# Pool mixing, latent attention, gated attention and feed-forward residual blocks

A Trainium2 kernel in raw Bass, and a series of changes to it. Each change is traced through the code, then its result is given.

The weights arrive as a stream of 209 tiles: the sync engine loads each into one of two `raw` slots, ACT makes `w_hi`, GpSimd makes `w_lo`, and PE consumes them from a ring of four. Activations are likewise split into high and low parts, and `three` adds three matmuls per product into PSUM banks. DVE evacuates the banks, takes score maxima, normalises softmax rows and forms the low parts, while ACT does exponentials, square roots, gates and the high parts. Attention runs as a pipeline over 16 latent heads and then 8 decayed heads, with slots chosen by parity. Order between engines comes from counted semaphores, and DVE also waits on its own increments, as in `settle`.

## The inputs

The reference program's inputs, by name, type and shape:

~~~text
x: float32 [1, 512, 1024]
positions: int32 [1, 512]
pool_norm: float32 [1, 1024]
pool_w_in: float32 [1, 1024, 4096]
pool_w_group: float32 [1, 4, 512, 512]
pool_scale: float32 [1, 2048]
pool_w_out: float32 [1, 2048, 1024]
mla_norm: float32 [1, 1024]
mla_w_in: float32 [1, 1024, 2752]
mla_q_norm: float32 [1, 384]
mla_w_q_b: float32 [1, 384, 3072]
mla_kv_norm: float32 [1, 256]
mla_w_kv_b: float32 [1, 256, 4096]
mla_w_out: float32 [1, 2048, 1024]
final_norm: float32 [1024]
mix_norm_g_2: float32 [1, 1024]
w_in_2: float32 [1, 1024, 2568]
b_f_2: float32 [1, 8]
sgu_ln_g_2: float32 [1, 512]
sgu_ln_b_2: float32 [1, 512]
w_s_2: float32 [1, 8, 128, 128]
b_s_2: float32 [1, 8, 128]
out_norm_g_2: float32 [1, 1024]
w_out_2: float32 [1, 1024, 1024]
ffn_norm_g_2: float32 [1, 1024]
w_gate_up_2: float32 [1, 1024, 5632]
w_down_2: float32 [1, 2816, 1024]
final_norm_g_2: float32 [1024]
~~~

## The kernel

This version passes the check below. Parts that the changes do not touch are left out, as marked.

~~~python
from contextlib import ExitStack
import numpy as np
import concourse.bass as bass
from concourse import mybir
P = 128
S = 512
NB = S // P
D = 1024
DC = D // P
POOL_W = 2048
WINDOWS = (2, 4, 8, 16)
PAD = max(WINDOWS)
PC = POOL_W // P
PG = PC // len(WINDOWS)
HEADS, NOPE, ROPE, VD = 16, 128, 64, 128
HALF = ROPE // 2
QC, KC = 384 // P, 256 // P
LC = QC + KC
MLA_SCALE = float(NOPE + ROPE) ** -0.5
GH = P // HALF
GROUPS = HEADS // GH
FOX_HEADS, FOX_D = 8, 64
FOX_PAIRS = FOX_HEADS // 2
D_ATTN = FOX_HEADS * FOX_D
SGU_G, SGU_D = 8, 64
D_SGU = SGU_G * SGU_D
AC = D_ATTN // P
SC = D_SGU // P
SGU_HALF = 64
FF = 2816
FC = FF // P
EPS = 1e-6
MASKED = -1e30
ROW = [P * b * (b + 1) // 2 for b in range(NB + 1)]
COLUMN = [sum(S - P * c for c in range(b)) for b in range(NB + 1)]
SCORE_BANK = (0, 0, 1, 2)
SCORE_AT = (0, P, 0, 0)
TWO_PI = 6.283185307179586
TWO_PI_PARTS = (6.28125, 0.0019340515136718750, 1.2556659146e-06)
ROUNDER = 12582912.0
COLUMN_SIZES = (("pool_norm", DC), ("pool_scale", PC), ("mla_norm", DC), ("q_norm", QC), ("kv_norm", KC),
                ("final_norm", DC), ("mix_norm", DC), ("out_norm", DC), ("ffn_norm", DC),
                ("final_norm_2", DC), ("b_s", SGU_G), ("inv_freq", 1), ("rope_sign", 1))
COLUMNS = {name: sum(n for _, n in COLUMN_SIZES[:i]) for i, (name, _) in enumerate(COLUMN_SIZES)}
N_COLUMNS = sum(n for _, n in COLUMN_SIZES)
TILE_SIZES = (("pool_u", PC), ("pool_z", PC), ("pool_group", PC * PG // 8), ("pool_out", PC), ("mla_in", LC + 2 + PC),
              ("heads", 5 * GROUPS), ("mla_out", PC), ("mix_qk", 8), ("mix_v", 4), ("mix_z", 8),
              ("mix_out", DC), ("ffn_up", 2 * FC), ("ffn_down", FC))
TILE = {name: sum(n for _, n in TILE_SIZES[:i]) for i, (name, _) in enumerate(TILE_SIZES)}
N_TILES = sum(n for _, n in TILE_SIZES)
RING = 4
RAW = 2
AHEAD = RING - 1
def sweep(engine, n, tail=0):
    turns = (n - tail) // RING
    for j in range(min(RING, n)):
        yield 0, j
    done = min(RING, n)
    if turns > 2:
        with engine.Fori(1, turns) as turn:
            for j in range(RING):
                yield turn, j
        done = turns * RING
    for unit in range(done, n):
        yield 0, unit
def starts(turn, j, n):
    return isinstance(turn, int) and j < n
class NormSemaphores:
    def __init__(self, sem, stage):
        self.x_ready = sem(f"{stage}_x_ready") if stage != "pool" else None
        self.xg_hi = sem(f"{stage}_xg_hi") if stage != "final" else None
        self.xg_lo = sem(f"{stage}_xg_lo") if stage != "final" else None
        self.squared = sem(f"{stage}_squared")
        self.summed = sem(f"{stage}_summed")
        self.mean = sem(f"{stage}_mean")
        self.prepared = sem(f"{stage}_prepared")
        self.inv = sem(f"{stage}_inv")
class HeadSemaphores:
    def __init__(self, sem, kind):
        self.scores = sem(f"{kind}_scores")
        self.peaks = sem(f"{kind}_peaks")
        self.exped = sem(f"{kind}_exped")
        self.transposed = sem(f"{kind}_transposed")
        self.prob_t_hi = sem(f"{kind}_prob_t_hi")
        self.prob_t_lo = sem(f"{kind}_prob_t_lo")
        self.weighted = sem(f"{kind}_weighted")
        self.out = sem(f"{kind}_out")
def build(nc, x_in, stream, columns, counts_in, positions, rows_in, w_s, w_f, spill, out):
    f32, f32r, i32 = mybir.dt.float32, mybir.dt.float32r, mybir.dt.int32
    ACT = mybir.ActivationFunctionType
    ALU = mybir.AluOpType
    X = mybir.AxisListType.X
    ctx = ExitStack()
    with ctx:
        def sem(name):
            return ctx.enter_context(nc.semaphore(name))
        def sb(name, shape, dtype=f32):
            return ctx.enter_context(nc.sbuf_tensor(name, shape, dtype))
        def place(kib, name, shape, dtype=f32):
            with ExitStack() as s:
                if kib:
                    s.enter_context(nc.sbuf_tensor(f"below_{name}", [P, int(kib * 256)], f32))
                return s.enter_context(nc.sbuf_tensor(name, shape, dtype))
        def plain(ap):
            return ap.bitcast(f32)
        raw = sb("raw", [P, RAW, 1024])
# ... lines 107 to 189 left out
        bank = [ctx.enter_context(nc.psum_tensor(f"bank{b}", [P, S], f32)) for b in range(8)]
        MEAN_BANK = 7
        def col(name, k=0):
            at = COLUMNS[name] + k
            return cols[:, at:at + 1]
        tile_loaded = [sem(f"tile_loaded_{i}") for i in range(RAW)]
        tile_hi, tile_lo, tile_used = sem("tile_hi"), sem("tile_lo"), sem("tile_used")
        cols_in, small_in, ln_in = sem("cols_in"), sem("small_in"), sem("ln_in")
        patterns, made = sem("patterns"), sem("made")
        x_loaded = [sem(f"x_loaded_{i}") for i in range(4)]
        norm = {n: NormSemaphores(sem, n) for n in ("pool", "mla", "mix", "ffn", "final")}
        steps = sem("dve_steps")
        asteps = sem("act_steps")
        in_evac, pooled_ready = sem("in_evac"), sem("pooled_ready")
        pooled_hi_done, pooled_lo_done = sem("pooled_hi_done"), sem("pooled_lo_done")
        z_silu = sem("z_silu")
        half_tile = sem("half_tile")
        y_ready = sem("y_ready")
        y_hi_done, y_lo_done = sem("y_hi_done"), sem("y_lo_done")
        Y_BEFORE = {"pool_out": 0, "mla_out": PC}
        bank_done = {n: sem(f"{n}_bank_done") for n in ("pool_out", "mla_out", "mix_out", "ffn_down")}
        pos_in, angle_ready, table_done = sem("pos_in"), sem("angle_ready"), sem("table_done")
        mla_evac, lat_squared, lat_summed = sem("mla_evac"), sem("lat_squared"), sem("lat_summed")
        lat_mean, lat_prepared, lat_inv = sem("lat_mean"), sem("lat_prepared"), sem("lat_inv")
        lat_ready, lat_hi_done, lat_lo_done = sem("lat_ready"), sem("lat_hi_done"), sem("lat_lo_done")
        rope_k_ready, rope_k_hi_done, rope_k_lo_done = sem("rope_k_ready"), sem("rope_k_hi_done"), sem("rope_k_lo_done")
        mz_silu = sem("mz_silu")
        x_spilled, x_back = sem("x_spilled"), sem("x_back")
        unit_done, unit_hi, unit_evac = sem("unit_done"), sem("unit_hi"), sem("unit_evac")
        turned, turned_hi_done, turned_lo_done, rope_q_in = sem("turned"), sem("turned_hi_done"), sem("turned_lo_done"), sem("rope_q_in")
        mla, fox = HeadSemaphores(sem, "mla_head"), HeadSemaphores(sem, "fox_head")
        probs = sem("mla_head_probs")
        qk_ready, qk_hi, qk_lo = sem("qk_ready"), sem("qk_hi"), sem("qk_lo")
        inv_t_sum, inv_t_ready = sem("inv_t_sum"), sem("inv_t_ready")
        token_summed, fv_hi_done, fv_lo_done = sem("token_summed"), sem("fv_hi_done"), sem("fv_lo_done")
        f_summed, gate_abs_ready, gate_log, log_f_ready = sem("f_summed"), sem("gate_abs_ready"), sem("gate_log"), sem("log_f_ready")
        c_summed, c_hi_done, c_ready, decay_in = sem("c_summed"), sem("c_hi_done"), sem("c_ready"), sem("decay_in")
        inv_both, decay_ones = sem("inv_both"), sem("decay_ones")
        z_gelu = sem("z_gelu")
        ln_prepared, ln_rstd, zvn_ready, zvn_hi_done, zvn_lo_done = (sem(n) for n in ("ln_prepared", "ln_rstd", "zvn_ready", "zvn_hi_done", "zvn_lo_done"))
# ... lines 230 to 235 left out
        UNITS = []
# ... lines 237 to 242 left out
        UNIT = {u: i for i, u in enumerate(UNITS)}
        def ends_tile(u):
            kind, g, j = u
            return kind == "rope" or (kind == "q" and j >= 2) or (kind == "v" and j == NB - 1)
        def unit_tile(u):
            kind, g, j = u
            return TILE["heads"] + 5 * g + (GH if kind == "v" else j)
        def wait_unit(engine, u):
            if ends_tile(u):
                engine.wait_ge(tile_used, unit_tile(u) + 1)
            else:
                engine.wait_ge(unit_done, sum(not ends_tile(o) for o in UNITS[:UNIT[u] + 1]))
        def hi_units(u):
            return sum(o[0] != "rope" for o in UNITS[:UNIT[u] + 1])
        block = ctx.enter_context(nc.Block())
        @block.sync
        def _(sp):
            for i in range(4):
                sp.dma_start(x[:, 2 * i:2 * i + 2, :], x_in[:, 2 * i:2 * i + 2, :]).then_inc(x_loaded[i], 16)
                if i == 0:
                    sp.dma_start(raw[:, 0, :], stream[0]).then_inc(tile_loaded[0], 16)
                if i == 3:
                    sp.dma_start(raw[:, 1, :], stream[1]).then_inc(tile_loaded[1], 16)
            for turn, j in sweep(sp, N_TILES):
                if not starts(turn, j, RAW):
                    sp.wait_ge(tile_lo, turn * RING + (j - RAW + 1))
                    sp.dma_start(raw[:, j % RAW, :], stream[turn * RING + j]).then_inc(tile_loaded[j % RAW], 16)
        @block.gpsimd
        def _(pool):
            pool.memset(ident[:], 0.0).then_inc(patterns, 1)
            pool.memset(mask[:], 0.0).then_inc(patterns, 1)
            pool.memset(upper[:], 1.0).then_inc(patterns, 1)
            pool.wait_ge(patterns, 3)
            pool.affine_select(out=ident[:], in_=ident[:], compare_op=ALU.not_equal, fill=1.0, base=0,
                               pattern=[[-1, P]], channel_multiplier=1).then_inc(patterns, 1)
            pool.affine_select(out=mask[:], in_=mask[:], compare_op=ALU.is_ge, fill=MASKED, base=0,
                               pattern=[[-1, P]], channel_multiplier=1).then_inc(patterns, 1)
            pool.affine_select(out=upper[:], in_=upper[:], compare_op=ALU.is_ge, fill=0.0, base=0,
                               pattern=[[1, P]], channel_multiplier=-1).then_inc(patterns, 1)
            for turn, j in sweep(pool, N_TILES):
                pool.wait_ge(tile_hi, turn * RING + (j + 1))
                pool.tensor_tensor(w_lo[:, j % RING, :], raw[:, j % RAW, :], plain(w_hi[:, j % RING, :]),
                                   ALU.subtract).then_inc(tile_lo, 1)
        @block.scalar
        def _(act):
            own = [0]
            def settle(instruction):
                own[0] += 1
                instruction.then_inc(asteps, 1)
                act.wait_ge(asteps, own[0])
            def split_tile(stage, turn, j):
                t = TILE[stage] + j + AHEAD
                if isinstance(turn, int) and t >= N_TILES:
                    return
                act.wait_ge(tile_loaded[t % RAW], turn * (16 * RING // RAW) + 16 * (t // RAW + 1))
                if not starts(turn, t, RING):
                    act.wait_ge(tile_used, turn * RING + (t - RING + 1))
                act.activation(w_hi[:, t % RING, :], raw[:, t % RAW, :], ACT.Copy).then_inc(tile_hi, 1)
            def norm_in(n, xg, sq, sqsum, gain, loaded=None):
                for k in range(DC):
                    if loaded:
                        act.wait_ge(loaded[k // 2], 16)
                    else:
                        act.wait_ge(n.x_ready, k + 1)
                    act.activation(xg[:, k, :], x[:, k, :], ACT.Copy, scale=gain(k)).then_inc(n.xg_hi, 1)
                    if k >= 3:
                        act.wait_ge(n.summed, k - 2)
                    act.activation(sq[:, k % 2, :] if k else sqsum[:], x[:, k, :], ACT.Square).then_inc(n.squared, 1)
            def norm_root(n):
                act.wait_ge(n.prepared, 1)
                act.activation(inv[:], mean_sq[:], ACT.Sqrt).then_inc(n.inv, 1)
# ... lines 314 to 342 left out
                def chunk_hi(turn, k):
                    act.wait_ge(ready, turn * RING + (k + 1))
                    if not starts(turn, k, RING):
                        act.wait_ge(tile_used, turn * RING + (TILE[stage] + k - RING + 1))
                    index = turn * RING + k
                    act.activation(y_hi[:, k % RING, :], z[:, index, :], ACT.Copy).then_inc(y_hi_done, 1)
# ... lines 349 to 359 left out
            def before_pool_out():
                act.wait_ge(tile_used, TILE["pool_out"])
                act.dma_start(pos_i[:], positions).then_inc(pos_in, 16)
# ... lines 363 to 387 left out
            act.activation(z[:, PC - 1, :], z[:, PC - 1, :], ACT.Silu).then_inc(mz_silu, 1)
            def unit_high(u):
                kind, g, j = u
                if kind == "v":
                    if u == ("v", 0, 0):
                        act.wait_ge(x_spilled, 16)
                    target = v_hi
                else:
                    target = k_hi if kind == "k" else q_hi
                wait_unit(act, u)
                act.activation(target[:, j, :], bank[6 + UNIT[u] % 2][:], ACT.Copy).then_inc(unit_hi, 1)
            def prepare(g, j):
                split_tile("heads", 0, 5 * g + j)
                unit_high(("k", g, j))
                unit_high(("q", g, j))
            def turn_split(g):
                act.wait_ge(turned, 2 * g + 2)
                if g:
                    act.wait_ge(rope_q_in, 256 * g)
                for i, t in enumerate((turned_1, turned_2)):
                    act.activation(turned_hi[:, i, :], t[:], ACT.Copy).then_inc(turned_hi_done, 1)
            def rope_rows(g):
                act.wait_ge(turned_lo_done, 2 * g + 2)
                for part, source in enumerate((turned_hi, turned_lo)):
                    for i in range(2):
                        at = HALF * (2 * part + i)
                        for h in range(GH):
                            act.dma_start(plain(rope_q[at:at + HALF, g % 2, h, :]),
                                          plain(source[HALF * h:HALF * h + HALF, i, :])).then_inc(rope_q_in, 16)
            def values_high(g):
                split_tile("heads", 0, 5 * g + GH)
                for b in range(NB):
                    unit_high(("v", g, b))
            def exps(s, h, target, scale):
                for b in range(NB):
                    act.wait_ge(s.peaks, 3 * h + SCORE_BANK[b] + 1)
                    if b == 0 and h:
                        act.wait_ge(s.transposed, NB * h)
                    n = P * (b + 1)
                    act.activation(target[:, ROW[b]:ROW[b + 1]], bank[SCORE_BANK[b]][:, SCORE_AT[b]:SCORE_AT[b] + n],
                                   ACT.Exp, bias=neg_peak[:, h % 2, b:b + 1], scale=scale,
                                   accum_out=row_sum[:, h % 2, b:b + 1]).then_inc(s.exped, 1)
            def transposed_high(s, h, target):
                if h:
                    act.wait_ge(s.weighted, h)
                for b in range(NB):
                    act.wait_ge(s.transposed, NB * h + b + 1)
                    act.activation(target[:, COLUMN[b]:COLUMN[b + 1]], bank[3 + b % 2][:, 0:S - P * b],
                                   ACT.Copy).then_inc(s.prob_t_hi, 1)
            for j in range(GH):
                prepare(0, j)
                if j == 2:
                    turn_split(0)
            rope_rows(0)
            values_high(0)
            exps(mla, 0, prob, MLA_SCALE)
            for h in range(HEADS):
                g, j = h // GH + 1, h % GH
                if g < GROUPS and j == 2:
                    rope_rows(g)
                transposed_high(mla, h, prob_t_hi)
                if h + 1 < HEADS:
                    exps(mla, h + 1, prob, MLA_SCALE)
                if g < GROUPS:
                    prepare(g, j)
                    if j == 1:
                        turn_split(g)
                    if j == GH - 1:
                        values_high(g)
            def before_mla_out():
                act.wait_ge(mla.weighted, HEADS)
                act.dma_start(x[:], spill).then_inc(x_back, 16)
            out_split("mla_out", mla.out, before_mla_out)
# ... lines 461 to 463 left out
            for k in range(DC):
                act.wait_ge(n.x_ready, k + 1)
                act.activation(mix_xg_hi[:, k, :], x[:, k, :], ACT.Copy, scale=gain12[:, k:k + 1]).then_inc(n.xg_hi, 1)
                if k >= 3:
                    act.wait_ge(n.summed, 2 * (k - 2))
                act.activation(mix_sq[:, k % 2, 0, :] if k else mix_sqsum[:, 0, :], x[:, k, :], ACT.Square).then_inc(n.squared, 1)
                act.activation(mix_sq[:, k % 2, 1, :] if k else mix_sqsum[:, 1, :], x[:, k, :], ACT.Square,
                               scale=col("final_norm", k)).then_inc(n.squared, 1)
            act.wait_ge(n.summed, 2 * (DC - 1))
            act.dma_start(ws_raw[:], w_s).then_inc(ws_in, 16)
            for u in range(8):
                split_tile("mix_qk", 0, u)
                if u == 0:
                    act.wait_ge(n.prepared, 1)
                    act.activation(inv_1[:], mean_sq[:], ACT.Sqrt).then_inc(n.inv, 1)
                    act.wait_ge(n.prepared, 2)
                    act.activation(inv[:], mean_sq[:], ACT.Sqrt).then_inc(n.inv, 1)
                else:
# ... lines 482 to 552 left out
            def act_high(turn, n):
                index = turn * 2 + n
                act.wait_ge(act_ready, index + 1)
                act.activation(act_hi[:, index, :], up[:, n % 2, :], ACT.Copy).then_inc(act_hi_done, 1)
# ... lines 557 to 581 left out
        def _(dve):
            own = [0]
            def settle(instruction):
                own[0] += 1
                instruction.then_inc(steps, 1)
                dve.wait_ge(steps, own[0])
            def norm_chunk(n, k, xg_hi, xg_lo, gain, pairs):
                dve.wait_ge(n.xg_hi, k + 1)
                dve.scalar_tensor_tensor(xg_lo[:, k, :], x[:, k, :], gain(k), plain(xg_hi[:, k, :]),
                                         ALU.mult, ALU.subtract).then_inc(n.xg_lo, 1)
                if k:
                    dve.wait_ge(n.squared, len(pairs) * (k + 1))
                    if k >= 2:
                        dve.wait_ge(n.summed, len(pairs) * (k - 1))
                    for total, square in pairs:
                        dve.tensor_tensor(total, total, square(k), ALU.add).then_inc(n.summed, 1)
            def norm_mean(n, b, source_scale=1.0 / D):
                dve.wait_ge(n.mean, 1)
                settle(dve.tensor_scalar(mean_sq[:], b[:], source_scale, EPS, ALU.mult, ALU.add))
                dve.reciprocal(mean_sq[:], mean_sq[:]).then_inc(n.prepared, 1)
            def take_bank(stage, n, k):
                if k < DC - 1:
                    dve.wait_ge(bank_done[stage], k + 1)
                else:
                    dve.wait_ge(tile_used, TILE[stage] + dict(TILE_SIZES)[stage])
                dve.tensor_tensor(x[:, k, :], bank[k][:], x[:, k, :], ALU.add).then_inc(n.x_ready, 1)
            def residual(stage, name, xg_hi, xg_lo, sq, sqsum, gain):
                n = norm[name]
                for k in range(DC + 1):
                    if k < DC:
                        take_bank(stage, n, k)
                    if k:
                        norm_chunk(n, k - 1, xg_hi, xg_lo, gain, [(sqsum[:], lambda c: sq[:, c % 2, :])])
            def out_low(stage):
                for turn, j in sweep(dve, PC):
                    dve.wait_ge(y_hi_done, turn * RING + (Y_BEFORE[stage] + j + 1))
                    index = turn * RING + j
                    dve.tensor_tensor(y_lo[:, j % RING, :], z[:, index, :], plain(y_hi[:, j % RING, :]),
                                      ALU.subtract).then_inc(y_lo_done, 1)
                    if stage == "pool_out" and isinstance(turn, int) and j == 3:
                        rope_angles()
# ... lines 623 to 651 left out
            settle(dve.tensor_copy(w_f_hi[:], w_f_raw[:]))
            dve.tensor_tensor(w_f_lo[:], w_f_raw[:], plain(w_f_hi[:]), ALU.subtract).then_inc(made, 1)
            for i in range(2):
                settle(dve.memset(u_pad[:, i, 0:PAD], 0.0))
            dve.wait_ge(n.inv, 1)
            def pooled_low(c):
                dve.wait_ge(pooled_hi_done, c + 1)
                dve.tensor_tensor(pooled_lo[:, c, :], pooled[:, c % 2, :], plain(pooled_hi[:, c, :]),
                                  ALU.subtract).then_inc(pooled_lo_done, 1)
            for c in range(PC):
                window = WINDOWS[c // PG]
                u = u_pad[:, c % 2, :]
                dve.wait_ge(tile_used, TILE["pool_u"] + c + 1)
                dve.tensor_tensor(u[:, PAD:], bank[c % 4][:], inv[:], ALU.mult).then_inc(in_evac, 1)
                dve.wait_ge(in_evac, c + 1)
                total, reach, spare = u, 1, (sum_a, sum_b)
                while reach < window:
                    target = spare[0]
                    settle(dve.tensor_tensor(target[:, 2 * reach:], total[:, 2 * reach:], total[:, reach:PAD + S - reach], ALU.add))
                    total, reach, spare = target, 2 * reach, spare[::-1]
                if c >= 2:
                    pooled_low(c - 2)
                    dve.wait_ge(pooled_lo_done, c - 1)
                dst = pooled[:, c % 2, :]
                edge = window - 1
                other = spare[0]
                dve.scalar_tensor_tensor(dst[:, edge:], total[:, PAD + edge:], 1.0 / window, u[:, PAD + edge:],
                                         ALU.mult, ALU.subtract)
                settle(dve.tensor_tensor(other[:, 0:edge], total[:, PAD:PAD + edge], counts[:, 0:edge], ALU.mult))
                dve.tensor_tensor(dst[:, 0:edge], other[:, 0:edge], u[:, PAD:PAD + edge], ALU.subtract).then_inc(pooled_ready, 1)
            for c in range(PC):
                dve.wait_ge(tile_used, TILE["pool_z"] + c + 1)
                dve.tensor_tensor(z[:, c, :], bank[c % 4][:], inv[:], ALU.mult).then_inc(in_evac, 1)
                if c < 2:
                    pooled_low(PC - 2 + c)
            for c in range(PC):
                if c % 2:
                    dve.wait_ge(tile_used, TILE["pool_group"] + c // 2 + 1)
                else:
                    dve.wait_ge(half_tile, c // 2 + 1)
# ... lines 692 to 696 left out
            norm_mean(norm["mla"], bank[MEAN_BANK])
            dve.wait_ge(norm["mla"].inv, 1)
            for u in range(LC + 2 + PC):
                dve.wait_ge(tile_used, TILE["mla_in"] + u + 1)
                source = bank[u % 4][:]
                if u < LC:
                    dve.tensor_tensor(lat[:, u, :], source, inv[:], ALU.mult).then_inc(mla_evac, 1)
                elif u == LC:
                    dve.wait_ge(table_done, 2)
                    dve.tensor_tensor(rope_a[:], source, cos[:], ALU.mult).then_inc(mla_evac, 1)
                elif u == LC + 1:
                    dve.scalar_tensor_tensor(rope_b[:], source, col("rope_sign"), sin[:], ALU.mult, ALU.mult).then_inc(mla_evac, 1)
# ... lines 709 to 738 left out
            def unit_low(u):
                kind, g, j = u
                hi, lo = {"k": (k_hi, k_lo), "q": (q_hi, q_lo), "v": (v_hi, v_lo)}[kind]
                dve.wait_ge(unit_hi, hi_units(u))
                dve.tensor_tensor(lo[:, j, :], bank[6 + UNIT[u] % 2][:], plain(hi[:, j, :]), ALU.subtract).then_inc(unit_evac, 1)
            def turn_half(g, j):
                u = ("rope", g, j)
                source = bank[6 + UNIT[u] % 2][:]
                wait_unit(dve, u)
                if j == 0:
                    if g:
                        dve.wait_ge(turned_lo_done, 2 * g)
                        dve.wait_ge(turned_hi_done, 2 * g)
                    settle(dve.tensor_tensor(turned_1[:], source, cos[:], ALU.mult))
                    dve.tensor_tensor(turned_2[:], source, sin[:], ALU.mult).then_inc(unit_evac, 1)
                else:
                    settle(dve.tensor_tensor(rope_t[:], source, sin[:], ALU.mult))
                    dve.tensor_tensor(turned_1[:], turned_1[:], rope_t[:], ALU.subtract).then_inc(turned, 1)
                    dve.wait_ge(turned, 2 * g + 1)
                    dve.tensor_tensor(rope_t[:], source, cos[:], ALU.mult).then_inc(unit_evac, 1)
                    dve.wait_ge(unit_evac, UNIT[u] + 1)
                    dve.tensor_tensor(turned_2[:], turned_2[:], rope_t[:], ALU.add).then_inc(turned, 1)
            def turned_low(g):
                for i, t in enumerate((turned_1, turned_2)):
                    dve.wait_ge(turned_hi_done, 2 * g + i + 1)
                    dve.tensor_tensor(turned_lo[:, i, :], t[:], plain(turned_hi[:, i, :]), ALU.subtract).then_inc(turned_lo_done, 1)
            def peaks(s, h, scale):
                for i, blocks in enumerate(((0, 1), (2,), (3,))):
                    dve.wait_ge(s.scores, 3 * h + i + 1)
                    for b in blocks:
                        t = dve.reduce_max(peak[:, h % 2, b:b + 1], bank[i][:, SCORE_AT[b]:SCORE_AT[b] + P * (b + 1)], X)
                    settle(t)
                    if h >= 2:
                        dve.wait_ge(s.exped, NB * (h - 1))
                    dve.tensor_scalar(neg_peak[:, h % 2, blocks[0]:blocks[-1] + 1], peak[:, h % 2, blocks[0]:blocks[-1] + 1],
                                      -scale, None, ALU.mult).then_inc(s.peaks, 1)
            def normalise(h):
                dve.wait_ge(mla.exped, NB * (h + 1))
                settle(dve.reciprocal(inv_sum[:, h % 2, :], row_sum[:, h % 2, :]))
                for b in range(NB):
                    dve.tensor_scalar(prob[:, ROW[b]:ROW[b + 1]], prob[:, ROW[b]:ROW[b + 1]], inv_sum[:, h % 2, b:b + 1],
                                      None, ALU.mult).then_inc(probs, 1)
            def transposed_low(s, h, hi, lo):
                for b in range(NB):
                    dve.wait_ge(s.prob_t_hi, NB * h + b + 1)
                    dve.tensor_tensor(lo[:, COLUMN[b]:COLUMN[b + 1]], bank[3 + b % 2][:, 0:S - P * b],
                                      plain(hi[:, COLUMN[b]:COLUMN[b + 1]]), ALU.subtract).then_inc(s.prob_t_lo, 1)
            def values_low(g):
                for b in range(NB):
                    unit_low(("v", g, b))
            for j in range(GH):
                unit_low(("k", 0, j))
                unit_low(("q", 0, j))
                if j < 2:
                    turn_half(0, j)
                if j == 2:
                    turned_low(0)
            values_low(0)
            peaks(mla, 0, MLA_SCALE)
            normalise(0)
            for h in range(HEADS):
                g, j = h // GH + 1, h % GH
                transposed_low(mla, h, prob_t_hi, prob_t_lo)
                if h + 1 < HEADS:
                    peaks(mla, h + 1, MLA_SCALE)
                dve.wait_ge(mla.weighted, h + 1)
                dve.wait_ge(mz_silu, h + 1)
                dve.tensor_tensor(z[:, h, :], bank[5][:], z[:, h, :], ALU.mult).then_inc(mla.out, 1)
                if g < GROUPS:
                    unit_low(("k", g, j))
                if h + 1 < HEADS:
                    normalise(h + 1)
                if g < GROUPS:
                    unit_low(("q", g, j))
                    if j < 2:
                        turn_half(g, j)
                    if j == 1:
                        turned_low(g)
                    if j == GH - 1:
                        values_low(g)
            out_low("mla_out")
            n = norm["mix"]
            dve.wait_ge(x_back, 16)
            pairs = [(mix_sqsum[:, i, :], lambda c, i=i: mix_sq[:, c % 2, i, :]) for i in range(2)]
            for k in range(DC + 1):
                if k < DC:
                    take_bank("mla_out", n, k)
                if k:
                    norm_chunk(n, k - 1, mix_xg_hi, mix_xg_lo, lambda c: gain12[:, c:c + 1], pairs)
            dve.wait_ge(n.mean, 1)
            settle(dve.tensor_scalar(mean_sq[:], bank[6][:], 1.0 / D, EPS, ALU.mult, ALU.add))
            dve.reciprocal(mean_sq[:], mean_sq[:]).then_inc(n.prepared, 1)
            dve.wait_ge(n.inv, 1)
            dve.wait_ge(n.mean, 2)
            settle(dve.tensor_tensor(mean_sq[:], bank[7][:], inv_1[:], ALU.mult))
            settle(dve.tensor_tensor(mean_sq[:], mean_sq[:], inv_1[:], ALU.mult))
            settle(dve.tensor_scalar(mean_sq[:], mean_sq[:], 1.0 / D, EPS, ALU.mult, ALU.add))
            dve.reciprocal(mean_sq[:], mean_sq[:]).then_inc(n.prepared, 1)
            dve.wait_ge(n.inv, 2)
            dve.tensor_tensor(inv[:], inv[:], inv_1[:], ALU.mult).then_inc(inv_both, 1)
            dve.wait_ge(inv_both, 1)
            def qk_low(u):
                hi, lo = (fq_hi, fq_lo) if u < 4 else (fk_hi, fk_lo)
                dve.wait_ge(qk_hi, u + 1)
                dve.tensor_tensor(lo[:, u % 4, :], qk_t[:, u % 2, :], plain(hi[:, u % 4, :]), ALU.subtract).then_inc(qk_lo, 1)
            for u in range(8):
                dve.wait_ge(tile_used, TILE["mix_qk"] + u + 1)
                if u >= 2:
                    qk_low(u - 2)
                    dve.wait_ge(qk_lo, u - 1)
                dve.scalar_tensor_tensor(qk_t[:, u % 2, :], bank[u % 4][:], FOX_D ** -0.5 if u < 4 else 1.0, inv[:],
                                         ALU.mult, ALU.mult).then_inc(qk_ready, 1)
                dve.scalar_tensor_tensor(x[:, u, :], x[:, u, :], col("final_norm", u), inv_1[:], ALU.mult, ALU.mult)
                if u == 0:
                    dve.wait_ge(inv_t_sum, 1)
                    dve.tensor_copy(inv_t[:], bank[5][:, 0:NB]).then_inc(inv_t_ready, 1)
                if u == 1:
                    dve.wait_ge(ws_in, 16)
                    w = ws_raw[:].rearrange("p (g i) -> p g i", g=SGU_G)
                    dve.memset(w[SGU_HALF:P, :, 0:SGU_HALF], 0.0).then_inc(ws_cut, 1)
                if u == 2:
                    dve.memset(plain(decay_q[:]), 1.0)
                    dve.memset(plain(decay_k[:]), 1.0).then_inc(decay_ones, 1)
            qk_low(6)
            qk_low(7)
# ... lines 864 to 868 left out
            dve.wait_ge(ws_hi_done, 1)
            dve.tensor_tensor(ws_lo[:], ws_raw[:], plain(ws_hi[:]), ALU.subtract).then_inc(ws_lo_done, 1)
            dve.wait_ge(f_summed, 1)
            for b in range(NB):
                t = dve.scalar_tensor_tensor(gate[:, b, :], bank[5][:, 8 * b:8 * b + 8], inv_t[:, b:b + 1], b_f[:],
                                             ALU.mult, ALU.add)
            settle(t)
            dve.scalar_tensor_tensor(gate_abs[:], gate[:], -1.0, gate[:], ALU.mult, ALU.max).then_inc(gate_abs_ready, 1)
            settle(dve.tensor_scalar(gate[:], gate[:], 0.0, None, ALU.min))
            dve.wait_ge(gate_log, 1)
# ... lines 879 to 898 left out
            for h in range(FOX_HEADS):
# ... lines 900 to 905 left out
                dve.tensor_tensor(attn[:, :, FOX_D * h:FOX_D * (h + 1)],
                                  bank[5][:, 0:NB * FOX_D].rearrange("p (b d) -> p b d", b=NB),
                                  inv_sum[:, h % 2, :].unsqueeze(2).to_broadcast([P, NB, FOX_D]), ALU.mult).then_inc(fox.out, 1)
                dve.wait_ge(sgu_mixed, h + 1)
                mine = zu[:, :, SGU_D * h:SGU_D * (h + 1)]
                dve.scalar_tensor_tensor(mine, bank[6 + h % 2][:, 0:NB * SGU_D].rearrange("p (b d) -> p b d", b=NB),
                                         col("b_s", h), mine, ALU.add, ALU.mult).then_inc(sgu_gated, 1)
            for i, source in enumerate((zu, attn)):
# ... lines 914 to 917 left out
                for b in range(NB):
                    dve.tensor_scalar(source[:, b, :], source[:, b, :], branch_inv[:, i, b:b + 1], None, ALU.mult).then_inc(branch_scaled, 1)
                for c in range(AC):
                    at = c + (AC if i == 0 else 0)
                    dve.wait_ge(merged_hi_done, AC * i + c + 1)
                    dve.scalar_tensor_tensor(merged_lo[:, at, :], bank[6 + c % 2][:], col("out_norm", at),
                                             plain(merged_hi[:, at, :]), ALU.mult, ALU.subtract).then_inc(merged_lo_done, 1)
            residual("mix_out", "ffn", ffn_xg_hi, ffn_xg_lo, ffn_sq, ffn_sqsum, lambda k: col("ffn_norm", k))
            norm_mean(norm["ffn"], bank[MEAN_BANK])
            dve.wait_ge(norm["ffn"].inv, 1)
            def act_low(turn, n):
                index = turn * 2 + n
                dve.wait_ge(act_hi_done, index + 1)
                dve.tensor_tensor(act_lo[:, index, :], up[:, n % 2, :], plain(act_hi[:, index, :]), ALU.subtract).then_inc(act_lo_done, 1)
            for turn, j in sweep(dve, 2 * FC):
                dve.wait_ge(tile_used, turn * RING + (TILE["ffn_up"] + j + 1))
                n = j // 2
                if j % 2 == 0:
                    dve.tensor_tensor(gated[:, n % 2, :], bank[j % 4][:], inv[:], ALU.mult).then_inc(ffn_evac, 1)
                    if not starts(turn, j, 4):
                        act_low(turn, n - 2)
                else:
                    if not starts(turn, j, 4):
                        dve.wait_ge(act_lo_done, turn * 2 + (n - 1))
                    dve.tensor_tensor(up[:, n % 2, :], bank[j % 4][:], inv[:], ALU.mult).then_inc(ffn_evac, 1)
                    dve.wait_ge(ffn_evac, turn * RING + (j + 1))
                    dve.wait_ge(gate_silu, turn * 2 + (n + 1))
                    dve.tensor_tensor(up[:, n % 2, :], up[:, n % 2, :], gated[:, n % 2, :], ALU.mult).then_inc(act_ready, 1)
            act_low(0, FC - 2)
            act_low(0, FC - 1)
            n = norm["final"]
            for k in range(DC):
                take_bank("ffn_down", n, k)
                if k:
                    dve.wait_ge(n.squared, k + 1)
                    if k >= 2:
                        dve.wait_ge(n.summed, k - 1)
                    dve.tensor_tensor(fin_sqsum[:], fin_sqsum[:], fin_sq[:, k % 2, :], ALU.add).then_inc(n.summed, 1)
            norm_mean(n, bank[0])
            dve.wait_ge(n.inv, 1)
            for k in range(DC):
                dve.scalar_tensor_tensor(x[:, k, :], x[:, k, :], col("final_norm_2", k), inv[:], ALU.mult, ALU.mult).then_inc(out_ready, 1)
        @block.tensor
        def _(pe):
            def three(target, a_hi, a_lo, b_hi, b_lo, start, stop):
                pe.matmul(target, a_hi, b_hi, start=start, stop=False)
                pe.matmul(target, a_hi, b_lo, start=False, stop=False)
                return pe.matmul(target, a_lo, b_hi, start=False, stop=stop)
            def wblock(t, i, width=P):
                return w_hi[:, t % RING, width * i:width * (i + 1)], w_lo[:, t % RING, width * i:width * (i + 1)]
            def wait_tile(turn, t):
                pe.wait_ge(tile_lo, turn * RING + (t + 1))
            def projection(stage, turn, j, b, xg_hi, xg_lo, xg_lo_done=None):
                t = TILE[stage] + j
                wait_tile(turn, t)
                for k in range(DC):
                    if xg_lo_done is not None:
                        pe.wait_ge(xg_lo_done, k + 1)
                    last = three(b[:], *wblock(t, k), xg_hi[:, k, :], xg_lo[:, k, :], k == 0, k == DC - 1)
                last.then_inc(tile_used, 1)
            def mean(sem_in, value, total, b, sem_out):
                pe.wait_ge(sem_in, value)
                pe.matmul(b[:], ones[:], total, start=True, stop=True).then_inc(sem_out, 1)
# ... lines 981 to 1053 left out
            def causal_mask(target, b):
                return pe.matmul(target[:, P * b:P * (b + 1)], ident_r[:], mask_r[:], start=False, stop=True)
# ... lines 1056 to 1072 left out
            def transposes(s, h, source, ready, value):
                pe.wait_ge(ready, value)
                for b in range(NB):
                    if NB * h + b >= 2:
                        pe.wait_ge(s.prob_t_lo, NB * h + b - 1)
                    for q in range(b, NB):
                        last = pe.transpose(bank[3 + b % 2][:, P * (q - b):P * (q - b + 1)],
                                            source[:, ROW[q] + P * b:ROW[q] + P * (b + 1)], ident[:])
                    last.then_inc(s.transposed, 1)
            def weigh_mla(h):
                if h:
                    pe.wait_ge(mla.out, h)
                j = h % GH
                pe.wait_ge(unit_evac, UNIT[("v", h // GH, NB - 1)] + 1)
                for b in range(NB):
                    pe.wait_ge(mla.prob_t_lo, NB * h + b + 1)
                    a = slice(VD * j, VD * (j + 1))
                    r = slice(COLUMN[b], COLUMN[b + 1])
                    last = three(bank[5][:, P * b:S], v_hi[:, b, a], v_lo[:, b, a], prob_t_hi[:, r], prob_t_lo[:, r],
                                 b == 0, b == NB - 1)
                last.then_inc(mla.weighted, 1)
            def prepare(g, j):
                unit(("k", g, j))
                unit(("q", g, j))
                if j < 2:
                    unit(("rope", g, j))
                if j == GH - 1:
                    for b in range(NB):
                        unit(("v", g, b))
# ... lines 1102 to 1232 left out
def kernel(x, positions, pool_norm, pool_w_in, pool_w_group, pool_scale, pool_w_out, mla_norm, mla_w_in,
# ... lines 1234 to 1247 left out
    def put(tile, at, part):
        stream[tile, :, at:at + part.shape[1]] = part
    def rows(w, k):
        return w[P * k:P * (k + 1)]
    def outputs(tile, w, at=0):
        for k in range(w.shape[0] // P):
            put(tile, at + P * k, rows(w, k))
# ... lines 1255 to 1295 left out
    def as_columns(v):
        return v.reshape(-1, P).T
    inv_freq = (1.0 / (10000.0 ** (np.arange(0, ROPE, 2, dtype=np.float32) / np.float32(ROPE)))).astype(np.float32)
    sign = np.repeat(np.array([-1, 1, -1, 1], np.float32), HALF)
    columns = np.concatenate([as_columns(v) for v in (
        pool_norm, pool_scale, mla_norm, mla_q_norm, mla_kv_norm, final_norm, mix_norm, out_norm, ffn_norm,
        final_norm_2, b_s, np.tile(inv_freq, GH), sign)], axis=1)
    counts = np.tile((1.0 / np.arange(1, PAD + 1)).astype(np.float32), (P, 1))
    lines = np.tile(np.concatenate([b_f, ln_g, ln_b]), (P, 1))
    w_f = w_in[:, gates:gates + FOX_HEADS].reshape(DC, P, FOX_HEADS).transpose(1, 0, 2).reshape(P, -1)
    arrays = {
# ... lines 1307 to 1310 left out
        "positions_in": np.tile(positions, (P, 1)),
# ... lines 1312 to 1317 left out
    args = [nc.dram_tensor(k, v.shape, mybir.dt.from_np(v.dtype), kind="ExternalInput").ap() for k, v in arrays.items()]
    spill = nc.dram_tensor("spill", (P, DC, S), mybir.dt.float32, kind="Internal").ap()
    out = nc.dram_tensor("out", (P, DC, S), mybir.dt.float32, kind="ExternalOutput").ap()
# ... lines 1321 to 1324 left out
~~~

## The check

Each version is built for the chip and then run in the instruction-level simulator with its race detector on. The run must end, and the outputs must be finite and agree with the reference within bounds. A version can fail by a data race (a PSUM bank conflict among them), a semaphore race, a deadlock, NaN or inf, wrong values, a read of memory that it has not written, or a refusal by the build. The simulator fills memory that was never written with NaN and refuses most reads of bytes that still belong to an earlier tile.

## Change 1, to the kernel above

~~~diff
--- before.py
+++ after.py
@@ -1,4 +1,5 @@
 from contextlib import ExitStack
+from types import SimpleNamespace
 import numpy as np
 import concourse.bass as bass
 from concourse import mybir
@@ -65,26 +66,6 @@
         yield 0, unit
 def starts(turn, j, n):
     return isinstance(turn, int) and j < n
-class NormSemaphores:
-    def __init__(self, sem, stage):
-        self.x_ready = sem(f"{stage}_x_ready") if stage != "pool" else None
-        self.xg_hi = sem(f"{stage}_xg_hi") if stage != "final" else None
-        self.xg_lo = sem(f"{stage}_xg_lo") if stage != "final" else None
-        self.squared = sem(f"{stage}_squared")
-        self.summed = sem(f"{stage}_summed")
-        self.mean = sem(f"{stage}_mean")
-        self.prepared = sem(f"{stage}_prepared")
-        self.inv = sem(f"{stage}_inv")
-class HeadSemaphores:
-    def __init__(self, sem, kind):
-        self.scores = sem(f"{kind}_scores")
-        self.peaks = sem(f"{kind}_peaks")
-        self.exped = sem(f"{kind}_exped")
-        self.transposed = sem(f"{kind}_transposed")
-        self.prob_t_hi = sem(f"{kind}_prob_t_hi")
-        self.prob_t_lo = sem(f"{kind}_prob_t_lo")
-        self.weighted = sem(f"{kind}_weighted")
-        self.out = sem(f"{kind}_out")
 def build(nc, x_in, stream, columns, counts_in, positions, rows_in, w_s, w_f, spill, out):
     f32, f32r, i32 = mybir.dt.float32, mybir.dt.float32r, mybir.dt.int32
     ACT = mybir.ActivationFunctionType
@@ -197,7 +178,11 @@
         cols_in, small_in, ln_in = sem("cols_in"), sem("small_in"), sem("ln_in")
         patterns, made = sem("patterns"), sem("made")
         x_loaded = [sem(f"x_loaded_{i}") for i in range(4)]
-        norm = {n: NormSemaphores(sem, n) for n in ("pool", "mla", "mix", "ffn", "final")}
+        def events(owner, names):
+            return SimpleNamespace(**{n: sem(f"{owner}_{n}") for n in names.split()})
+        norm = {n: events(n, names + " squared summed mean prepared inv")
+                for n, names in (("pool", "xg_hi xg_lo"), ("mla", "x_ready xg_hi xg_lo"), ("mix", "x_ready xg_hi xg_lo"),
+                                 ("ffn", "x_ready xg_hi xg_lo"), ("final", "x_ready"))}
         steps = sem("dve_steps")
         asteps = sem("act_steps")
         in_evac, pooled_ready = sem("in_evac"), sem("pooled_ready")
@@ -217,7 +202,8 @@
         x_spilled, x_back = sem("x_spilled"), sem("x_back")
         unit_done, unit_hi, unit_evac = sem("unit_done"), sem("unit_hi"), sem("unit_evac")
         turned, turned_hi_done, turned_lo_done, rope_q_in = sem("turned"), sem("turned_hi_done"), sem("turned_lo_done"), sem("rope_q_in")
-        mla, fox = HeadSemaphores(sem, "mla_head"), HeadSemaphores(sem, "fox_head")
+        mla, fox = (events(n, "scores peaks exped transposed prob_t_hi prob_t_lo weighted out")
+                    for n in ("mla_head", "fox_head"))
         probs = sem("mla_head_probs")
         qk_ready, qk_hi, qk_lo = sem("qk_ready"), sem("qk_hi"), sem("qk_lo")
         inv_t_sum, inv_t_ready = sem("inv_t_sum"), sem("inv_t_ready")
~~~

The change removes NormSemaphores and HeadSemaphores and builds the same groups of semaphores with a local function events, which returns a SimpleNamespace. Two things are to be checked: whether every attribute read from a norm entry, mla or fox is among the names passed to events for that owner, and whether mla and fox each receive their own eight semaphores when the generator is unpacked.

The removed class stored None as `x_ready` of pool and as `xg_hi` and `xg_lo` of final. `events` makes 7 semaphores for pool, 8 each for mla, mix and ffn, and 6 for final, under the same name strings, so only the three None entries disappear. None could serve neither `wait_ge` nor `then_inc`. In `norm_in` the read of `n.x_ready` stands in the `else` of `if loaded:`. The final stage uses `take_bank`, `n.squared`, `n.summed`, `norm_mean` and `n.inv`: `x_ready`, `squared`, `summed`, `mean`, `prepared` and `inv`, six names of six. Every read finds its attribute.

Unpacking into `mla, fox` draws twice from a generator over two owners. Each draw calls `sem(f"{owner}_{n}")` for `scores peaks exped transposed prob_t_hi prob_t_lo weighted out`, first with `mla_head`, then with `fox_head`. Each `sem` call enters a fresh `nc.semaphore(name)`, so the two objects share nothing. The eight names are those that `peaks`, `exps`, `transposes`, `transposed_high`, `transposed_low` and `weigh_mla` read, and every count keeps its meaning.

Verdict: it passes the check.

Result: the version passed the check.

## Change 2, to the kernel above

This one passes the check and is taken as given; a later change starts from it.

~~~diff
--- before.py
+++ after.py
@@ -51,13 +51,13 @@
 RING = 4
 RAW = 2
 AHEAD = RING - 1
-def sweep(engine, n, tail=0):
-    turns = (n - tail) // RING
-    for j in range(min(RING, n)):
-        yield 0, j
-    done = min(RING, n)
-    if turns > 2:
-        with engine.Fori(1, turns) as turn:
+def sweep(engine, n, tail=0, first=0):
+    turn_1, turns = max(1, -(-first // RING)), (n - tail) // RING
+    done = min(turn_1 * RING, n)
+    for unit in range(first, done):
+        yield 0, unit
+    if turns > turn_1 + 1:
+        with engine.Fori(turn_1, turns) as turn:
             for j in range(RING):
                 yield turn, j
         done = turns * RING
@@ -263,10 +263,26 @@
                     sp.dma_start(raw[:, 0, :], stream[0]).then_inc(tile_loaded[0], 16)
                 if i == 3:
                     sp.dma_start(raw[:, 1, :], stream[1]).then_inc(tile_loaded[1], 16)
-            for turn, j in sweep(sp, N_TILES):
+            def load(turn, j):
                 if not starts(turn, j, RAW):
                     sp.wait_ge(tile_lo, turn * RING + (j - RAW + 1))
                     sp.dma_start(raw[:, j % RAW, :], stream[turn * RING + j]).then_inc(tile_loaded[j % RAW], 16)
+            def rope_rows(g):
+                sp.wait_ge(turned_lo_done, 2 * g + 2)
+                for part, source in enumerate((turned_hi, turned_lo)):
+                    for i in range(2):
+                        at = HALF * (2 * part + i)
+                        for h in range(GH):
+                            sp.dma_start(plain(rope_q[at:at + HALF, g % 2, h, :]),
+                                         plain(source[HALF * h:HALF * h + HALF, i, :])).then_inc(rope_q_in, 16)
+            for turn, j in sweep(sp, TILE["heads"]):
+                load(turn, j)
+            for g in range(GROUPS):
+                for i in range(5):
+                    load(0, TILE["heads"] + 5 * g + i)
+                rope_rows(g)
+            for turn, j in sweep(sp, N_TILES, first=TILE["mla_out"]):
+                load(turn, j)
         @block.gpsimd
         def _(pool):
             pool.memset(ident[:], 0.0).then_inc(patterns, 1)
@@ -397,8 +413,8 @@
                 wait_unit(act, u)
                 act.activation(target[:, j, :], bank[6 + UNIT[u] % 2][:], ACT.Copy).then_inc(unit_hi, 1)
             def prepare(g, j):
+                unit_high(("k", g, j))
                 split_tile("heads", 0, 5 * g + j)
-                unit_high(("k", g, j))
                 unit_high(("q", g, j))
             def turn_split(g):
                 act.wait_ge(turned, 2 * g + 2)
@@ -406,18 +422,11 @@
                     act.wait_ge(rope_q_in, 256 * g)
                 for i, t in enumerate((turned_1, turned_2)):
                     act.activation(turned_hi[:, i, :], t[:], ACT.Copy).then_inc(turned_hi_done, 1)
-            def rope_rows(g):
-                act.wait_ge(turned_lo_done, 2 * g + 2)
-                for part, source in enumerate((turned_hi, turned_lo)):
-                    for i in range(2):
-                        at = HALF * (2 * part + i)
-                        for h in range(GH):
-                            act.dma_start(plain(rope_q[at:at + HALF, g % 2, h, :]),
-                                          plain(source[HALF * h:HALF * h + HALF, i, :])).then_inc(rope_q_in, 16)
             def values_high(g):
-                split_tile("heads", 0, 5 * g + GH)
                 for b in range(NB):
                     unit_high(("v", g, b))
+                    if b == 0:
+                        split_tile("heads", 0, 5 * g + GH)
             def exps(s, h, target, scale):
                 for b in range(NB):
                     act.wait_ge(s.peaks, 3 * h + SCORE_BANK[b] + 1)
@@ -436,15 +445,12 @@
                                    ACT.Copy).then_inc(s.prob_t_hi, 1)
             for j in range(GH):
                 prepare(0, j)
-                if j == 2:
+                if j == 1:
                     turn_split(0)
-            rope_rows(0)
             values_high(0)
             exps(mla, 0, prob, MLA_SCALE)
             for h in range(HEADS):
                 g, j = h // GH + 1, h % GH
-                if g < GROUPS and j == 2:
-                    rope_rows(g)
                 transposed_high(mla, h, prob_t_hi)
                 if h + 1 < HEADS:
                     exps(mla, h + 1, prob, MLA_SCALE)
@@ -791,7 +797,7 @@
                 unit_low(("q", 0, j))
                 if j < 2:
                     turn_half(0, j)
-                if j == 2:
+                if j == 1:
                     turned_low(0)
             values_low(0)
             peaks(mla, 0, MLA_SCALE)
@@ -801,14 +807,12 @@
                 transposed_low(mla, h, prob_t_hi, prob_t_lo)
                 if h + 1 < HEADS:
                     peaks(mla, h + 1, MLA_SCALE)
+                    normalise(h + 1)
                 dve.wait_ge(mla.weighted, h + 1)
                 dve.wait_ge(mz_silu, h + 1)
                 dve.tensor_tensor(z[:, h, :], bank[5][:], z[:, h, :], ALU.mult).then_inc(mla.out, 1)
                 if g < GROUPS:
                     unit_low(("k", g, j))
-                if h + 1 < HEADS:
-                    normalise(h + 1)
-                if g < GROUPS:
                     unit_low(("q", g, j))
                     if j < 2:
                         turn_half(g, j)
~~~

## Change 3, on top of change 2

~~~diff
--- before.py
+++ after.py
@@ -445,7 +445,7 @@
                                    ACT.Copy).then_inc(s.prob_t_hi, 1)
             for j in range(GH):
                 prepare(0, j)
-                if j == 1:
+                if j == 2:
                     turn_split(0)
             values_high(0)
             exps(mla, 0, prob, MLA_SCALE)
@@ -797,7 +797,7 @@
                 unit_low(("q", 0, j))
                 if j < 2:
                     turn_half(0, j)
-                if j == 1:
+                if j == 2:
                     turned_low(0)
             values_low(0)
             peaks(mla, 0, MLA_SCALE)
~~~

The change moves turn_split(0) on the scalar engine and turned_low(0) on the vector engine from after step j == 1 to after step j == 2. Two things are to be checked: whether turned_1 and turned_2 stay unchanged until both calls have read them, and whether the tile that split_tile awaits in prepare(0, 2) can be loaded before turned_lo_done lets rope_rows(0) proceed.

`turn_half(0, 0)` writes `turned_1` and `turned_2`, and `turn_half(0, 1)` updates both. The next writer is `turn_half(1, 0)`, behind `dve.wait_ge(turned_lo_done, 2 * g)` and the same wait on `turned_hi_done`, both at 2. The two buffers stay unchanged until both later calls have read them.

The sync engine loads tiles 79 to 83 and then stands in `rope_rows(0)` at `turned_lo_done` 2. Slot 0 has received the even tiles 0 to 82, which is 42 loads, so `tile_loaded[0]` stops at 672. On ACT, `prepare(0, 2)` does the k unit and then calls `split_tile("heads", 0, 5 * g + j)`: t = 79 + 2 + 3 = 84, which asks for 16 * 43 = 688. Tile 84 is the first load of group 1, queued behind `rope_rows(0)`.

`turn_split(0)` now follows `prepare(0, 2)`, so `turned_hi_done` stays 0. ACT has given five `unit_hi`, while DVE's `unit_low(("q", 0, j))` at j == 2 needs 6 and stands ahead of `turned_low(0)`. Thus `turned_lo_done` stays 0, sync never issues tile 84, and the circle is closed.

Verdict: it deadlocks.

Result: the version deadlocked.

~~~text
DeadlockException: Deadlock detected!
simulate(): machine quiescent with 18 timeline(s) still parked — deadlock:
  core 0 I-120: parked on SemWait { wait: SyncWait { sync_type: semaphore, id: 189, ant_name: Some("turned_lo_done"), wait_mode: sem_ge_imm, wait_value: Some(2), wait_reg: None }, receive_overhead_ns: 0 }
  core 0 I-2635: parked on SemWait { wait: SyncWait { sync_type: semaphore, id: 185, ant_name: Some("unit_hi"), wait_mode: sem_ge_imm, wait_value: Some(6), wait_reg: None }, receive_overhead_ns: 7 }
  core 0 I-2637: parked on DeviceAcquire { device: Engine { engine: DVE, component: WAIT_STAGE }, role: OTHER, parts: DeviceParts { mask: 65535, mode: 0 } }
  core 0 I-2639: parked on DeviceAcquire { device: Engine { engine: DVE, component: WAIT_STAGE }, role: OTHER, parts: DeviceParts { mask: 65535, mode: 0 } }
[cut]
~~~

## Change 4, to the kernel above

~~~diff
--- before.py
+++ after.py
@@ -1,4 +1,5 @@
 from contextlib import ExitStack
+from types import SimpleNamespace
 import numpy as np
 import concourse.bass as bass
 from concourse import mybir
@@ -197,7 +198,11 @@
         cols_in, small_in, ln_in = sem("cols_in"), sem("small_in"), sem("ln_in")
         patterns, made = sem("patterns"), sem("made")
         x_loaded = [sem(f"x_loaded_{i}") for i in range(4)]
-        norm = {n: NormSemaphores(sem, n) for n in ("pool", "mla", "mix", "ffn", "final")}
+        def events(owner, names):
+            return SimpleNamespace(**{n: sem(f"{owner}_{n}") for n in names.split()})
+        norm = {n: events(n, names + " squared summed mean prepared inv")
+                for n, names in (("pool", "xg_hi xg_lo"), ("mla", "x_ready xg_hi xg_lo"), ("mix", "x_ready xg_hi xg_lo"),
+                                 ("ffn", "x_ready xg_hi xg_lo"), ("final", "x_ready"))}
         steps = sem("dve_steps")
         asteps = sem("act_steps")
         in_evac, pooled_ready = sem("in_evac"), sem("pooled_ready")
@@ -217,7 +222,8 @@
         x_spilled, x_back = sem("x_spilled"), sem("x_back")
         unit_done, unit_hi, unit_evac = sem("unit_done"), sem("unit_hi"), sem("unit_evac")
         turned, turned_hi_done, turned_lo_done, rope_q_in = sem("turned"), sem("turned_hi_done"), sem("turned_lo_done"), sem("rope_q_in")
-        mla, fox = HeadSemaphores(sem, "mla_head"), HeadSemaphores(sem, "fox_head")
+        mla, fox = (events(n, "scores peaks exped transposed prob_t_hi prob_t_lo weighted out")
+                    for n in ("mla_head", "fox_head"))
         probs = sem("mla_head_probs")
         qk_ready, qk_hi, qk_lo = sem("qk_ready"), sem("qk_hi"), sem("qk_lo")
         inv_t_sum, inv_t_ready = sem("inv_t_sum"), sem("inv_t_ready")
~~~

The change builds norm, mla and fox with a local function events that returns a SimpleNamespace, while the two semaphore classes stay defined. Two things are to be checked: whether the generator over "mla_head" and "fox_head" yields exactly the two objects that the assignment unpacks, and whether no code reads an attribute, such as x_ready of pool or xg_hi of final, that events does not create.

The generator runs over the tuple `("mla_head", "fox_head")`, so unpacking takes one object for `mla`, one for `fox`, and finds it exhausted. `n` is evaluated at each draw, so the first call makes `mla_head_scores` to `mla_head_out` and the second makes `fox_head_scores` to `fox_head_out`: eight fresh semaphores each, under the class's old names. The target receives exactly two distinct objects.

`events` gives `squared summed mean prepared inv` to all five norm owners, `xg_hi xg_lo` to all but final, and `x_ready` to all but pool. Where `NormSemaphores` put None, the attribute is now absent. `norm_in` reads `n.x_ready` only when `loaded` is not given. The final loop on DVE calls `take_bank`, which increments `x_ready`, and never `norm_chunk`, the reader of `xg_hi` and `xg_lo`. A None could not have stood in `wait_ge` or `then_inc` in the kernel above, so no use is lost. The two classes that stay defined are no longer called and create no semaphore, so the total remains 37 for the norms and 16 for the heads.

Verdict: it passes the check.

Result: the version passed the check.

## Change 5, on top of change 1

~~~diff
--- before.py
+++ after.py
@@ -657,7 +657,6 @@
                     total, reach, spare = target, 2 * reach, spare[::-1]
                 if c >= 2:
                     pooled_low(c - 2)
-                    dve.wait_ge(pooled_lo_done, c - 1)
                 dst = pooled[:, c % 2, :]
                 edge = window - 1
                 other = spare[0]
~~~

The change removes the vector engine's wait on pooled_lo_done that followed pooled_low(c - 2) in the pool loop. Two things are to be checked: whether the wait on pooled_hi_done shows that the scalar engine has finished reading pooled[:, c % 2, :], and whether the read of that slot by pooled_low(c - 2) is ordered before the instructions that write dst.

`pooled_low(c - 2)` begins with a wait on `pooled_hi_done` at c - 1 and uses `pooled_hi[:, c - 2, :]`, the rounded copy of the slot. That count stands for the copies of chunks 0 to c - 2, so the scalar engine's read of `pooled[:, c % 2, :]` is finished there. The first place holds.

The subtract in `pooled_low(c - 2)` reads `pooled[:, c % 2, :]` itself and increments `pooled_lo_done`. At c == 2 it reads slot 0. The next DVE instruction is the `scalar_tensor_tensor` into `dst[:, edge:]`, with window 2 and edge 1, so it writes columns 1 to 511 of slot 0. DVE's last wait is the one on `pooled_hi_done`, ahead of the read. `settle` counts `steps`, which the subtract does not raise, and the next `settle` follows the write. Nothing orders the read before this overwrite, so the two race on `pooled`.

The Trainium skill, in "VectorE: DVE Perf Modes", shows stale data on this engine for a read after a write; here the check's ordering rule is what breaks.

Verdict: it fails with a data race.

Result: the version failed with a data race.

~~~text
RaceCondition: Single-core race (core 0)
WRITE(pooled) without proper synchronization with prior op READ(pooled) which is DVE instruction #38, but this WRITE is only synchronized with DVE instructions through #37.
Prior Instruction I-1998 : DVE TensorTensor wait:S[pooled_hi_done]>=1 out=[dt.float32r@pooled_1_set:[[8192, 128], [1, 512]]] in=[dt.float32@pooled_set:[[1024, 128], [1, 512]], dt.float32@pooled_0_set:[[8192, 128], [1, 512]]] op=AluOpType.subtract  update:S[pooled_lo_done]++1
[cut]
~~~
